# A change to a kernel

A Trainium2 kernel in raw Bass. Each change is traced through the code before it is run; then its result is given, and at the end why.

## The inputs

From the reference program:

~~~python
D_MODEL = 1024
BATCH = 1
SEQ = 512
DEPTH = 1
D_A = 512
HEAD_DIM_A = 128
N_HEADS_A = D_A // HEAD_DIM_A
CHUNK_A = 64
N_HEADS_B = 8
HEAD_DIM_B = 64
D_B = N_HEADS_B * HEAD_DIM_B
IDX_HEADS = 8
IDX_DIM = 64
TOPK_MAX = 256
Q_BLOCK = 128
N_BUCKETS = 32
MAX_DISTANCE = 128
ALPHA = (2 * DEPTH) ** 0.25
BETA = (8 * DEPTH) ** -0.25
LN_EPS = 1e-5
RMS_EPS = 1e-6
SPLITS = [D_A, D_A, D_A, D_A, D_B, D_B, D_B, D_B, IDX_HEADS * IDX_DIM, IDX_DIM, IDX_HEADS, D_MODEL, D_MODEL]
N_IN = sum(SPLITS)
kernel_name = "hgrn2_dsa_gated_hybrid_deepnorm"
_drawn_inputs = setup_inputs
def setup_inputs(seed: int = 0) -> dict:
    key = jax.random.key(seed)
    ks = jax.random.split(key, 12)
    f32 = jnp.float32
    x = jax.random.normal(ks[0], (BATCH, SEQ, D_MODEL), f32)
    w_in = jax.random.normal(ks[1], (DEPTH, D_MODEL, N_IN), f32) * D_MODEL ** -0.5
    b_in = jax.random.normal(ks[2], (DEPTH, N_IN), f32) * 0.02
    w_up_a = jax.random.normal(ks[3], (DEPTH, D_A, D_MODEL), f32) * (D_A ** -0.5) * BETA
    w_up_b = jax.random.normal(ks[4], (DEPTH, D_B, D_MODEL), f32) * (D_B ** -0.5) * BETA
    w_out = jax.random.normal(ks[5], (DEPTH, D_MODEL, D_MODEL), f32) * (D_MODEL ** -0.5) * BETA
    lb_logits = jax.random.normal(ks[6], (DEPTH, D_A), f32) * 0.5
    norm_a_g = 1.0 + 0.02 * jax.random.normal(ks[7], (DEPTH, D_A), f32)
    rel_bias = jax.random.normal(ks[8], (N_BUCKETS, N_HEADS_B), f32) * 0.5
    ln_g = 1.0 + 0.02 * jax.random.normal(ks[9], (DEPTH, D_MODEL), f32)
    ln_b = 0.02 * jax.random.normal(ks[10], (DEPTH, D_MODEL), f32)
    return {"x": x, "w_in": w_in, "b_in": b_in, "w_up_a": w_up_a, "w_up_b": w_up_b, "w_out": w_out,
            "lb_logits": lb_logits, "norm_a_g": norm_a_g, "rel_bias": rel_bias, "ln_g": ln_g, "ln_b": ln_b}
def setup_inputs(seed=0):
    import zlib
    import numpy as np
    out = dict(_drawn_inputs(seed))
    spreads = {}
    factors = {'b_in': 8.0,
     'w_up_b': 2.876,
     'norm_a_g': 8.0,
     'rel_bias': 8.0,
     'ln_g': 2.845,
     'ln_b': 2.92}
    for name, (base, spread) in spreads.items():
        noise = np.random.default_rng([zlib.crc32(name.encode()), seed]).standard_normal(out[name].shape)
        drawn = base * np.exp(spread * noise) if base else spread * noise
        out[name] = __import__('jax').numpy.asarray(drawn.astype(out[name].dtype))
    for name, factor in factors.items():
        out[name] = (out[name] * factor).astype(out[name].dtype)
    return out
~~~

## The kernel

This version passes the check below. Parts that the changes do not touch are left out, as marked.

~~~python
from contextlib import ExitStack
import numpy as np
import concourse.bass as bass
from concourse import mybir
F32 = mybir.dt.float32
F32R = mybir.dt.float32r
I32 = mybir.dt.int32
ALU = mybir.AluOpType
ACT = mybir.ActivationFunctionType
P = 128
D_MODEL, SEQ, DEPTH = 1024, 512, 1
D_A = D_B = 512
HEADS_A, HEADS_B, HEADS_I = 4, 8, 8
# ... lines 14 to 17 left out
KT = D_MODEL // P
TB = SEQ // P
UW = 256
# ... lines 21 to 28 left out
UNITS = ["kiwi", "qi0", "qi1", "zb0", "zb1", "za0", "za1", "qb0", "kb0", "vb0", "vb1", "qb1", "kb1",
         "ia0", "ia1", "fa0", "fa1", "qa0", "qa1", "ga0", "ga1", "ga2", "ga3",
         "gb0", "gb1", "up0", "gb2", "up1", "gb3", "up2", "up3"]
NMAIN = len(UNITS)
# ... lines 33 to 36 left out
WKI = 64 + HEADS_I
NPROJ = [sum(n != "kiwi" and not n.startswith("up") for n in UNITS[:u]) for u in range(NMAIN + 1)]
DOTS = [(b, h) for b in range(1, TB) for h in range(HEADS_I)]
ITEMS = [(b, 4 * g + h) for g in range(2) for b in range(TB) for h in range(4)]
GROUPS = [(g, b) for g in range(2) for b in range(TB)]
QK0 = len(DOTS)
TREE0 = QK0 + len(ITEMS)
# ... lines 44 to 50 stand in the diff
LO_FROM = {19: 73}
SLOTS = {8: 2, 9: 0, 10: 1, 11: 2, 12: 0, 13: 1, 14: 2, 17: 2}
Q_DOTS = 4 * 3
Q_ITEM = [39 + 2 * (i // 2) if i < 16 else 55 + 4 * ((i - 16) // 2) // 3 for i in range(len(ITEMS))]
Q_ATTEND = [Q_ITEM[4 * (i // 4) + 3] + (4 if i < 16 else 3) for i in range(len(ITEMS))]
Q_GROUP = [Q_ATTEND[4 * n + 3] + 1 for n in range(len(GROUPS))]
# ... lines 57 to 63 stand in the diff
FIRST = ((0, 1), (1, 2), (2, 4), (4, 6), (6, 8))
WARM = 8
DMA_SCRATCH, CONST_BYTES, ALIGNED = 4096, 128, 6144
FAR_COPIES = [sum(b >= 2 and h % 4 < 2 for b, h in ITEMS[:i + 1]) for i in range(len(ITEMS))]
# ... lines 68 to 73 left out
def hybrid_kernel(nc, x_t, x_tok, w_units, w_kiwi, b_cols, b_ia, b_vb, lb_cols, g_cols, rel_bias,
                  ln_g, ln_b, one_hot, ident, causal, tree_masks, out):
    with ExitStack() as ctx:
        def sb(name, shape, dt=F32, stack=ctx):
            return stack.enter_context(nc.sbuf_tensor(name, shape, dt))
        def sem(name):
            return ctx.enter_context(nc.semaphore(name))
        sb("align", [P, (ALIGNED - DMA_SCRATCH - CONST_BYTES) // 4])
        x_hi, x_lo = (sb(n, [P, KT, SEQ], F32R) for n in ("x_hi", "x_lo"))
        w_raw = sb("w_raw", [P, 2, KT * UW])
        w_parts, x_raw, gate_a, x_res = [], [], [], []
        for n in ("hi", "lo"):
# ... lines 86 to 95 left out
            sb(f"over_{n}", [P, 3 * KT * UW])
        w_hi, w_lo = w_parts
# ... lines 98 to 100 left out
        with ExitStack() as s:
            with ExitStack() as s2:
# ... lines 103 to 109 stand in the diff
            with ExitStack() as s2:
                relus = sb("relus", [P, 2, SEQ], stack=s2)
            q_lo_23 = sb("q_lo_23", [P, 2, SEQ], F32R, s)
            v_b = sb("v_b", [P, TB, D_B], stack=s)
            with ExitStack() as s2:
                kiwi_raw = sb("kiwi_raw", [P, KT, WKI], stack=s2)
                kiwi_hi, kiwi_lo = (sb(n, [P, KT, WKI], F32R, s2) for n in ("kiwi_hi", "kiwi_lo"))
# ... lines 117 to 124 left out
        with ExitStack() as s:
# ... lines 126 to 138 left out
            att = sb("att", [P, 2, TB, SEQ], stack=s)
            with ExitStack() as s2:
                sq_hi, sq_lo = (sb(n, [P, 2, SEQ], F32R, s2) for n in ("sq_hi", "sq_lo"))
            far = sb("far", [P, 4, 2, SEQ // 2], stack=s)
# ... lines 143 to 169 left out
        bias = sb("bias", [P, 2 * NMAIN])
# ... lines 171 to 177 left out
        prob_sum, prob_rcp = sb("prob_sum", [P, 4]), sb("prob_rcp", [P, 4])
        stats, aggr, rstd = sb("stats", [P, TB, 2, 6]), sb("aggr", [P, TB, 2]), sb("rstd", [P, TB, 2])
# ... lines 180 to 185 stand in the diff
        t5_row = nc.dram_tensor("t5_row", [HEADS_B, T5W], F32).ap()
# ... lines 187 to 193 stand in the diff
        k_hi_done, q_hi_done, wi_done, kiwi_out, k_twice = (
            sem(n) for n in ("k_hi_done", "q_hi_done", "wi_done", "kiwi_out", "k_twice"))
# ... lines 196 to 206 left out
        hi_done, lo_done, lo_dve = sem("hi_done"), sem("lo_done"), sem("lo_dve")
        part_done = sem("part_done")
        proj_out = [sem(f"proj_out{j}") for j in range(2)]
        log_full, log_out = sem("log_full"), [sem(f"log_out{j}") for j in range(2)]
        turn_full, turn_out = sem("turn_full"), [sem(f"turn_out{j}") for j in range(2)]
        pv_done, recur_done = sem("pv_done"), sem("recur_done")
# ... lines 213 to 219 left out
        reset_set, far_f_done, far_done = sem("reset_set"), sem("far_f_done"), sem("far_done")
        dist_end, dist_done = sem("dist_end"), sem("dist_done")
        att_zero, att_done = sem("att_zero"), sem("att_done")
        fac_done, qk_done = sem("fac_done"), sem("qk_done")
        sq_hi_done, sq_done, sq_lo_done = (sem(n) for n in ("sq_hi_done", "sq_done", "sq_lo_done"))
# ... lines 225 to 230 stand in the diff
        def unit_width(u):
            return WKI if u < NMAIN and UNITS[u] == "kiwi" else UW
        def raw(u):
            return kiwi_raw if u == 0 else w_raw[:, u % 2, :].rearrange("p (k n) -> p k n", k=KT)
        def slot(u):
            return SLOTS.get(u, (u + 1) % 2 if 8 < u < 17 else u % 2)
# ... lines 237 to 249 left out
        def wait_split_target(eng, u):
            if u == 8:
                for i in range(2):
                    wait_proj_out(eng, "zb1", i)
                return
            gb3, up2, up3 = (UNITS.index(n) for n in ("gb3", "up2", "up3"))
            last = {NMAIN: gb3, NMAIN + 1: gb3, NMAIN + 2: up2, NMAIN + 3: up3}.get(u)
            if last is None:
                last = max([v for v in range(1, u) if slot(v) == slot(u)], default=0)
            if last >= 1:
                eng.wait_ge(part_done, parts(JOINT.get(last, last), 1))
        def parts(u, i):
            return 2 * u + i if u > 1 else 1 + i if u else 3
# ... lines 263 to 279 stand in the diff
            return [j for j in range(len(FIRST)) if FIRST[j][0] == k]
        def wait_proj_out(eng, name, i):
            eng.wait_ge(proj_out[i], NPROJ[UNITS.index(name)] + 1)
        def wait_log_out(eng, idx):
            eng.wait_ge(log_out[idx % 2], idx // 2 + 1)
        def wait_turn_out(eng, idx):
            eng.wait_ge(turn_out[idx % 2], idx // 2 + 1)
        def wait_tree_out(eng, p):
            wait_log_out(eng, TREE0 + NTREE * (p + 1) - 2)
            wait_log_out(eng, TREE0 + NTREE * (p + 1) - 1)
        def wait_lvl_multiplied(eng, p, lv):
            eng.wait_ge(log_full, TREE0 + NTREE * p + TREE.index(("lv", lv)) + 1)
# ... lines 292 to 297 left out
        def rows(h):
            return slice(64 * (h % 2), 64 * (h % 2) + 64)
# ... lines 300 to 307 left out
        def queries(b):
            return slice(b * P, b * P + P)
        def wait_products(eng, p, lv):
            eng.wait_ge(qk_done, 11 * p + min(2 * lv, 11))
# ... lines 312 to 318 stand in the diff
            return tile.rearrange("p (n w) -> p n w", w=2 * h)
        def strided(base, dims):
            return bass.AP(base.tensor, base.offset, [list(base.ap[0])] + dims)
        def forget_tiles(p):
            return (dec_1, log_1) if p else (dec, k_c)
        def att_blocks(a):
            return strided(att[:, a, 0, 0:P], [[SEQ + P, TB], [1, P]])
# ... lines 326 to 329 left out
        def wait_dist(eng, p, lv):
            eng.wait_ge(dist_done, 6 * p + lv)
# ... lines 332 to 349 left out
        def _(sp):
            def load_half(u, a):
                c = slice(a * KT // 2 * UW, (a + 1) * KT // 2 * UW)
                sp.dma_start(w_raw[:, u % 2, c], w_units[u - 1][:, c]).then_inc(w_in[u % 2][a], 16)
            def both_halves(g):
                for i in range(2):
                    wait_proj_out(sp, f"qb{g}", i)
                    for h in (4 * g + 2 * i, 4 * g + 2 * i + 1):
                        for tile in (q_hi(h), q_lo(h)):
                            sp.dma_start(tile[rows(h + 1), :].bitcast(F32), tile[rows(h), :].bitcast(F32)).then_inc(q_twice[g][i], 16)
            for k in range(KT):
                sp.dma_start(x_tile(k), x_t[:, k, :]).then_inc(x_in[k], 16)
# ... lines 362 to 370 stand in the diff
            sp.dma_start(bias[:], b_cols).then_inc(early_in, 16)
            sp.dma_start(id_sb[:], ident).then_inc(early_in, 16)
            for u in range(3, NU):
                wait_lo(sp, u - 2, 4)
                if u == 21:
                    wait_lvl_multiplied(sp, 0, 4)
# ... lines 377 to 405 left out
        def _(pe):
# ... lines 407 to 410 left out
            def wait_piece(u, k):
                if k % 2 == 0:
                    wait_lo(pe, u, k // 2 + 1)
            def wait_bank(u, i):
                pe.wait_ge(proj_out[i], 1 if u == 3 else NPROJ[u])
            def quarter_f(u, i, j):
# ... lines 417 to 419 left out
                for k in range(4 * j, 4 * j + 4):
                    if i == 0:
                        wait_piece(u, k)
                    mm = split_product(proj_bank[i][:], w_hi[:, slot(u), k, c], w_lo[:, slot(u), k, c],
                                       x_hi[:, k, :], x_lo[:, k, :], k == 0, k == KT - 1)
                if j == 1:
                    mm.then_inc(part_done, 1)
            def opening():
                def queries_product(u, i, k):
# ... lines 429 to 447 stand in the diff
                def kiwi(k):
                    if k % 4 == 0:
                        pe.wait_ge(kiwi_hi_done, k // 4 + 1)
                    wait_piece(0, k)
                    return split_product(kiwi_bank[0:WKI, :], kiwi_hi[:, k, :], kiwi_lo[:, k, :],
                                         x_hi[:, k, :], x_lo[:, k, :], k == 0, k == KT - 1)
# ... lines 454 to 466 left out
            def quarter_joint(u, n):
# ... lines 468 to 470 left out
                dst, two = proj_bank[t % 2][:].rearrange("p (s n) -> p s n", s=2), slice(slot(u), slot(u) + 2)
                for k in range(4 * j, 4 * j + 4):
# ... lines 473 to 475 left out
                    mm = split_product(dst, x_hi[:, k, queries(t)], x_lo[:, k, queries(t)],
# ... lines 477 to 479 left out
            def turn_wi():
                pe.wait_ge(wi_done, 1)
                pe.wait_ge(early_in, 32)
                for t in range(TB):
                    mm = nc.tensor.transpose(turn_bank[0][:, t * HEADS_I:(t + 1) * HEADS_I], wi_t[:, queries(t)],
# ... lines 485 to 488 left out
            def quarter_up(u, i, j):
# ... lines 490 to 499 left out
                for k in range(4 * j, 4 * j + 4):
                    if i == 0:
                        wait_piece(u, k)
                    mm = split_product(up_bank[fill % 4][:], w_hi[:, slot(u), k, c], w_lo[:, slot(u), k, c],
                                       o_hi[:, k, :], o_lo[:, k, :], k % 4 == 0, k % 4 == 3)
                if j == 1:
                    mm.then_inc(part_done, 1)
            def log_slot(idx):
                if idx >= 2:
                    wait_log_out(pe, idx - 2)
# ... lines 510 to 525 stand in the diff
                if b == 0 and h % 2 == 0:
                    pe.wait_ge(q_twice[h // 4][h // 2 % 2], 16 * 4)
                    wait_proj_out(pe, f"kb{h // 4}", h // 2 % 2)
                n = (b + 1) * P
                nc.tensor.matmul(dst[:, 0:n], q_hi(h)[:, queries(b)], k_hl(h)[:, 0:n], start=True, stop=False)
                nc.tensor.matmul(dst[:, 0:n], q_lo(h)[:, queries(b)], k_hl(h)[:, 0:n],
                                 start=False, stop=True).then_inc(log_full, 1)
            def turn_probs(i):
# ... lines 534 to 537 left out
                for c in range(b + 1):
                    mm = nc.tensor.transpose(turn_bank[i % 2][:, queries(c)], prob[:, i % 4, queries(c)], id_sb[:])
                mm.then_inc(turn_full, 1)
            def attend(i):
# ... lines 542 to 549 left out
                for c in range(b + 1):
                    for e in range(2):
                        mm = nc.tensor.matmul(out_bank[n % 2][rows(e), queries(h % 4 // 2)],
# ... lines 553 to 557 left out
            def tree(p, n):
# ... lines 559 to 561 left out
                if kind == "diag":
# ... lines 563 to 565 left out
                    for a in range(2):
                        for t in range(TB):
                            c = (a * TB + t) * 32
                            for i in range(0, P, 32):
                                block = slice(t * P + i, t * P + i + 32)
                                mm = nc.tensor.matmul(dst[i:i + 32, c:c + 32], k_a[:, 2 * p + a, block],
                                                      q_a[:, 2 * p + a, block], start=True, stop=True)
                elif kind == "lv":
# ... lines 574 to 577 left out
                    for a in range(2):
                        for t in range(TB):
# ... lines 580 to 593 left out
                                    parts = [(key[:, 32 * i:32 * i + 32], query[:, 16 * i:16 * i + 16], 32 * i, 0)
                                             for i in range(4)]
# ... lines 596 to 618 stand in the diff
                for s in range(TB):
                    mm = nc.tensor.matmul(bank[:, s * P:SEQ], v_a[:, s, queries(h)], att[:, h % 2, s, s * P:SEQ],
                                          start=(s == 0), stop=(s == TB - 1), skip_group_check=True)
                mm.then_inc(recur_done, 1)
            def mean_square(h):
                i = len(ITEMS) + h
# ... lines 625 to 638 stand in the diff
                for i in items_at(q - 2):
# ... lines 640 to 645 stand in the diff
                    if q == Q_TREE[h // 2] + 9:
                        recur(h)
                    if q == Q_TREE[h // 2] + 10:
                        mean_square(h)
            pe.wait_ge(pool_set, 1)
            for n in range(WARM):
                nc.tensor.matmul(turn_bank[1][:, 0:P], ones_sb[:], ones_sb[:], start=True, stop=True)
# ... lines 653 to 663 left out
            for half in range(2):
                wait_lo(pe, NMAIN + 2 * half + 1, 4)
                for t in range(TB):
                    bank = y_bank[half][t]
# ... lines 668 to 673 left out
                    for k in range(KT):
# ... lines 675 to 677 left out
                        if half == 0:
                            mm = split_product(bank[:], *m, x_hi[:, k, :], x_lo[:, k, :], k == 0, k == KT - 1)
                        else:
                            mm = split_product(bank[:].rearrange("p (s n) -> p s n", s=2), *m,
                                               w_hi[:, 0:2, k, :], w_lo[:, 0:2, k, :], k == 0, k == KT - 1)
                    mm.then_inc(y_full, 1)
        @block.scalar
        def _(act):
            def round_tiles(u, k, done):
                nc.scalar.activation(split_target(u, kiwi_hi, x_hi, w_hi)[:, k, :], raw(u)[:, k, :],
                                     ACT.Copy).then_inc(done, 1)
            def split_first(j):
                act.wait_ge(first_in[j], 16)
# ... lines 691 to 697 stand in the diff
                    wait_split_target(act, u)
                round_tiles(u, slice(4 * a, 4 * a + 4), hi_done)
            def round_x(k):
                act.wait_ge(x_in[k], 16)
                nc.scalar.activation(x_hi[:, k, :], x_tile(k), ACT.Copy).then_inc(x_hi_done, 1)
            def leave_bank(u, i):
# ... lines 704 to 710 left out
                func, b_col = ACT.Identity, bias[:, c:c + 1]
                if kind == "ki":
                    nc.scalar.activation(k_hi2[0:64, :], kiwi_bank[0:64, :], ACT.Identity,
                                         bias=bias[0:64, c:c + 1]).then_inc(k_hi_done, 1)
                    nc.scalar.activation(wi_t, kiwi_bank[64:WKI, :], ACT.Identity,
# ... lines 716 to 724 stand in the diff
                        act.wait_ge(row_out, 16)
                    if name == "kb0" and i == 0:
                        act.wait_ge(t5_done, 2)
                    for h in (2 * tile, 2 * tile + 1):
                        nc.scalar.activation((q_hi if kind == "qb" else k_hl)(h)[rows(h), :], proj_bank[i][rows(h), :],
                                             ACT.Identity, bias=bias[rows(h), c:c + 1]).then_inc(qk_hi_done, 1)
                    return
                elif kind in ("zb", "za"):
                    n = 2 * (u - UNITS.index("zb0")) + i
                    if n == 0:
                        act.wait_ge(x_lo_done, KT)
                    nc.scalar.activation(gate_tiles(n, 1)[:, 0, :], proj_bank[i][:], ACT.Sigmoid, bias=b_col).then_inc(z_sig, 1)
                    return
                elif kind in ("fa", "qa"):
                    dst = (cum if kind == "fa" else q_a)[:, tile, :]
                    if name == "fa0" and i == 0:
                        act.wait_ge(pen_done, TB - 1)
                elif kind == "ga":
                    dst = gate_tiles(tile, 1)[:, 0, :]
# ... lines 744 to 746 left out
                else:
                    dst, func = g_b[:, tile % 4, :], ACT.Sigmoid
                    if tile == 0:
                        act.wait_ge(branch_a, HEADS_A)
                    elif tile >= 4:
                        act.wait_ge(mix_done, tile - 3)
                nc.scalar.activation(dst, proj_bank[i][:], func, bias=b_col).then_inc(proj_out[i], 1)
            def relu(i):
                b, h = DOTS[i]
                act.wait_ge(log_full, i + 1)
# ... lines 757 to 763 stand in the diff
                wait_log_out(act, QK0 + i)
                if i >= 4:
                    act.wait_ge(rcp_done, i // 2 - 1)
                n = (b + 1) * P
                nc.scalar.activation(prob[:, i % 4, 0:n], prob[:, i % 4, 0:n], ACT.Exp,
                                     bias=nmax[:, i % 4:i % 4 + 1], scale=-1.0,
# ... lines 770 to 823 left out
            def tree_copy(p, n):
# ... lines 825 to 829 left out
                bank = log_bank[idx % 2]
                if p:
                    act.wait_ge(recur_done, 2)
                else:
                    act.wait_ge(att_zero, 1)
                if kind == "lv" and m == 0:
                    for odd in range(2):
                        src = bank[64 * odd:64 * odd + 64, 0:4 * 64].rearrange("p (a t n) -> p a t n", a=2, t=TB // 2)
                        base = att[0:64, 0, odd, odd * P + 64:odd * P + P]
                        ins = nc.scalar.activation(strided(base, [[TB * SEQ, 2], [2 * (SEQ + P), TB // 2], [1, 64]]),
                                                   src, ACT.Copy)
                elif kind == "lv":
                    h = LEVELS[m]
                    for row, col in ((0, 0), (64, 32)):
                        keys = slice(row, row + h)
# ... lines 845 to 861 stand in the diff
                    act.wait_ge(att_zero, 1)
                for i in range(0, P, 32):
                    block = strided(att[i:i + 32, 0, 0, i:i + 32], [[TB * SEQ, 2], [SEQ + P, TB], [1, 32]])
                    nc.scalar.activation(block, att_d[i:i + 32], ACT.Copy).then_inc(att_done, 1)
            def squares(h):
                act.wait_ge(recur_done, h + 1)
                if h >= 2:
                    act.wait_ge(branch_a, h - 1)
                nc.scalar.activation(square[:, h % 2, :], out_bank[h % 2][:], ACT.Square).then_inc(sq_done, 1)
                nc.scalar.activation(sq_hi[:, h % 2, :], out_bank[h % 2][:], ACT.Square).then_inc(sq_hi_done, 1)
            def inverse_rms(h):
                i = len(ITEMS) + h
                act.wait_ge(turn_full, i + 1)
                nc.scalar.activation(square[:, h % 2, :], turn_bank[i % 2][:], ACT.Ln,
                                     bias=eps[:, 0:1]).then_inc(turn_out[i % 2], 1)
# ... lines 877 to 882 left out
            def side(q):
# ... lines 884 to 905 left out
                        tree_copy(p, n)
                for p in range(2):
# ... lines 908 to 913 stand in the diff
                for p in range(2):
                    if q == Q_TREE[p] + 8:
                        expand(p)
                for h in range(HEADS_A):
                    if q == Q_TREE[h // 2] + 9:
                        squares(h)
                    if q == Q_TREE[h // 2] + 10:
                        inverse_rms(h)
            nc.scalar.preload_act_table_set("sigmoid_and_others")
            for k in range(KT):
# ... lines 924 to 931 stand in the diff
            nc.scalar.activation(ones_r[:], ones_sb[:], ACT.Copy).then_inc(ones_done, 1)
            act.wait_ge(early_in, 32)
            for q in range(4 * NMAIN):
# ... lines 935 to 984 left out
        def _(dve):
# ... lines 986 to 1003 left out
            def turn_t5(h):
                dve.wait_ge(t5_in, 16)
                src = t5_turned[:, h:h + 4, 2 * P - 1:2 * P]
                nc.vector.tensor_copy(t5[:, h:h + 4, :], strided(src, [[2 * P, 4], [-1, 2 * P]])).then_inc(t5_done, 1)
            def leave_bank(u, i):
                name = UNITS[u]
                kind = name[:2]
                if name == "kiwi" and i == 0:
                    dve.wait_ge(k_hi_done, 1)
                    dve.wait_ge(wi_done, 1)
                    nc.vector.scalar_tensor_tensor(out=k_lo2[0:64, :], in0=kiwi_bank[0:64, :],
                                                   scalar=bias[0:64, 2 * u:2 * u + 1], in1=k_hi2[0:64, :].bitcast(F32),
                                                   op0=ALU.add, op1=ALU.subtract).then_inc(kiwi_out, 1)
                    dve.wait_ge(kiwi_out, 1)
                    nc.vector.tensor_copy(k_lo2[64:P, :], k_lo2[0:64, :]).then_inc(k_twice, 1)
# ... lines 1019 to 1030 stand in the diff
                    if name == "qb0" and i == 1:
                        dve.wait_ge(relu_used, len(DOTS))
                    for e in range(2):
                        h = 2 * tile + e
                        dve.wait_ge(qk_hi_done, hi_before + e + 1)
                        hi = (q_hi if kind == "qb" else k_hl)(h)[rows(h), :]
                        lo = q_lo(h)[rows(h), :] if kind == "qb" else k_hl(h)[rows(h + 1), :]
                        ins = nc.vector.scalar_tensor_tensor(out=lo, in0=proj_bank[i][rows(h), :],
                                                             scalar=bias[rows(h), c:c + 1], in1=hi.bitcast(F32),
                                                             op0=ALU.add, op1=ALU.subtract)
                    ins.then_inc(proj_out[i], 1)
# ... lines 1042 to 1185 left out
            def level_products(p, lv):
# ... lines 1187 to 1199 left out
                    return
                nc.vector.tensor_tensor(groups(k_c[:, ring, :], h)[:, :, 0:h], v[:, :, 0:h], k[:, :, 0:h],
# ... lines 1202 to 1208 stand in the diff
                dve.wait_ge(log_full, idx + 1)
                if kind == "diag":
                    if p:
                        dve.wait_ge(att_done, 4)
                    else:
                        dve.wait_ge(att_zero, 1)
                    mask = strided(masks_sb[:, 16 * (len(LEVELS) - 2):], [[0, 2 * TB], [1, 32]])
                    nc.vector.copy_predicated(att_d[:].rearrange("p a t n -> p (a t) n"), mask,
                                              strided(bank[:], [[32, 2 * TB], [1, 32]])).then_inc(log_out[idx % 2], 1)
                    return
                before = ("lv", m - 1) if m > 2 else ("diag", 0)
                wait_log_out(dve, TREE0 + NTREE * p + TREE.index(before))
# ... lines 1221 to 1224 left out
            def square_lo(h):
                dve.wait_ge(sq_done, h + 1)
                dve.wait_ge(sq_hi_done, h + 1)
                nc.vector.tensor_tensor(sq_lo[:, h % 2, :], square[:, h % 2, :], sq_hi[:, h % 2, :].bitcast(F32),
                                        ALU.subtract).then_inc(sq_lo_done, 1)
            def gate_branch_a(h):
# ... lines 1231 to 1234 left out
                root = square[:, h % 2, :]
                nc.vector.tensor_tensor(root, out_bank[h % 2][:], root, ALU.mult).then_inc(out_out[h % 2], 1)
# ... lines 1237 to 1247 stand in the diff
                done = lo_dve if u else kiwi_lo_done
                nc.vector.tensor_tensor(split_target(u, kiwi_lo, x_lo, w_lo)[:, k, :], raw(u)[:, k, :],
                                        split_target(u, kiwi_hi, x_hi, w_hi)[:, k, :].bitcast(F32),
                                        ALU.subtract).then_inc(done, 1)
# ... lines 1252 to 1362 left out
                if m is not None:
                    merge(m)
# ... lines 1365 to 1371 stand in the diff
                split_lo(0, j)
            dve.wait_ge(early_in, 32)
            for q in range(4 * NMAIN):
# ... lines 1375 to 1404 left out
        def _(pool):
# ... lines 1406 to 1439 left out
            def far_factors(p):
                pool.wait_ge(seg_decay, 5 * (p + 1))
                for n, (dst, x, y) in enumerate(((far_f[:, 2, :, 1:2], far_f[:, 2, :, 2:3], far_g[:, :, 2:3]),
# ... lines 1443 to 1447 left out
                    nc.gpsimd.tensor_tensor(dst, x, y, ALU.mult).then_inc(far_f_done, 1)
            def clear_att():
                pool.wait_ge(cum_done, 4)
                pool.wait_ge(k_done, 4)
                nc.gpsimd.memset(att_d[:], 0.0)
                for a in range(2):
# ... lines 1454 to 1460 stand in the diff
                                split_lo(u, piece)
                if q == Q_ITEM[0] - 1:
                    bias_and_penalty(0)
                    bias_and_penalty(1)
                for i in items_at(q):
                    if i + 2 < len(ITEMS):
# ... lines 1467 to 1502 left out
        kind = name[:2]
# ... lines 1504 to 1534 left out
~~~

## The check

Each version is built for the chip and then run in the instruction-level simulator with its race detector on. The run must end, and the outputs must be finite and agree with the reference within bounds. A version can fail by a data race, a semaphore race, a deadlock, NaN or inf, wrong values, a read of memory that it has not written, or a refusal by the build. The simulator fills memory that was never written with NaN and refuses most reads of bytes that still belong to an earlier tile. The race detector takes semaphore waits and drains, with what follows from them, as order. Queue order serves between TensorE's matmuls and transposes, except in the row-tile case below; on another engine it does not order a compute instruction's write after an earlier compute instruction's read, whatever the distance. It also counts as data races, when nothing orders them, two engines on one PSUM bank and 32-partition quadrant, reads included; two matmuls from different row tiles of one tiling mode into one bank and quadrant; and two Pool instructions in which different Q7 cores both read or both write the same 16 partitions, the cores being counted from each operand's start partition. A wait on an engine's compute instruction covers its earlier compute instructions. Most reads of SBUF or PSUM bytes last written under another tensor's name are refused, padding included.

## Change 1, to the kernel above

~~~diff
--- before.py
+++ after.py
@@ -44,7 +44,7 @@
 N_CONSTS = 6
 T5W = 3 * P
 TREE = [("diag", 0), ("lv", 0), ("lv", 1), ("lv", 2), ("lv", 3), ("lv", 4),
-        ("lv", 5), ("lv", 6), ("128", 0), ("256", 0), ("256", 1)]
+        ("lv", 5), ("lv", 6), ("256", 0), ("256", 1)]
 NTREE = len(TREE)
 JOINT = {UNITS.index(n + "0"): UNITS.index(n + "1") for n in ("vb", "ia")}
 EARLY_HI = {9: 30, 10: 32, 13: 46, 14: 48, 17: 61, 18: 65, 19: 69}
@@ -57,7 +57,8 @@
 Q_PREP = (64, 68)
 Q_NEAR = (72, 81)
 Q_TREE = (73, 83)
-TREE_AT = (0, 1, 2, 2, 4, 4, 6, 6, 7, 7, 7)
+TREE_AT = (0, 1, 2, 2, 4, 4, 6, 6, 7, 7), (1, 1, 2, 2, 4, 4, 6, 6, 7, 7)
+FAR_AT = 7
 Q_MERGE = Q_TREE[1] + 11
 LO_DVE = tuple(range(Q_PREP[0] // 4 + 1, Q_MERGE // 4 + 2))
 ROUNDS = TOPK // 8
@@ -103,7 +104,7 @@
                 k_hi2, k_lo2 = (sb(n, [P, SEQ], F32R, s2) for n in ("k_hi2", "k_lo2"))
             q_lo_01 = sb("q_lo_01", [P, 2, SEQ], F32R, s)
             with ExitStack() as s2:
-                q_hl = sb("q_hl", [P, HEADS_I, SEQ], F32R, s2)
+                q_hi4, q_lo4 = (sb(n, [P, HEADS_I // 2, SEQ], F32R, s2) for n in ("q_hi4", "q_lo4"))
             q_hi_g1, q_lo_g1 = (sb(n, [P, 4, SEQ], F32R, s) for n in ("q_hi_g1", "q_lo_g1"))
             score = {b: sb(f"score{b}", [P, (b + 1) * P], stack=s) for b in range(1, TB)}
             wi_t = score[TB - 1][64:WKI, :]
@@ -180,6 +181,7 @@
         ps = [ctx.enter_context(nc.psum_tensor(f"bank{i}", [P, 512], F32)) for i in range(8)]
         proj_bank, log_bank, turn_bank, out_bank = ps[0:2], ps[2:4], ps[4:6], ps[6:8]
         kiwi_bank = out_bank[0]
+        dots_bank = log_bank + out_bank
         first_bank = proj_bank, (out_bank[1], turn_bank[1])
         up_bank = log_bank + turn_bank
         y_bank = [out_bank + proj_bank, log_bank + turn_bank]
@@ -187,7 +189,8 @@
         x_in = [sem(f"x_in{k}") for k in range(KT)]
         w_in = [[sem(f"w_in{j}_{a}") for a in range(2)] for j in range(2)]
         first_in = [sem(f"first_in{j}") for j in range(len(FIRST))]
-        second_in, second_hi_done = [sem(f"second_in{j}") for j in range(KT // 2)], sem("second_hi_done")
+        second_in = [sem(f"second_in{j}") for j in range(len(FIRST))]
+        second_hi_done, second_lo_done = sem("second_hi_done"), sem("second_lo_done")
         early_in = sem("early_in")
         kiwi_hi_done, kiwi_lo_done, first_hi_done, first_lo_done = (
             sem(n) for n in ("kiwi_hi_done", "kiwi_lo_done", "first_hi_done", "first_lo_done"))
@@ -225,6 +228,7 @@
         rms_done, branch_a, ones_done = (sem(n) for n in ("rms_done", "branch_a", "ones_done"))
         o_hi_done, o_lo_done = sem("o_hi_done"), sem("o_lo_done")
         mix_done, m_hi_done, m_lo_done = (sem(n) for n in ("mix_done", "m_hi_done", "m_lo_done"))
+        mid_full, mid_out = sem("mid_full"), sem("mid_out")
         y_full, y_aggr = sem("y_full"), sem("y_aggr")
         ln_log, ln_rstd, y_done = sem("ln_log"), sem("ln_rstd"), sem("y_done")
         rounds = topk_rounds()
@@ -263,17 +267,15 @@
         def wait_lo(eng, u, n):
             if u == 0:
                 eng.wait_ge(kiwi_lo_done, n)
-            elif u == 1:
-                eng.wait_ge(first_lo_done, len(FIRST))
+            elif u < 3:
+                eng.wait_ge((first_lo_done, second_lo_done)[u - 1], len(FIRST))
             elif u in LO_DVE:
                 eng.wait_ge(lo_dve, 4 * LO_DVE.index(u) + n)
             else:
-                eng.wait_ge(lo_done, 4 * (u - 2 - sum(d < u for d in LO_DVE)) + n)
+                eng.wait_ge(lo_done, 4 * (u - 3 - sum(d < u for d in LO_DVE)) + n)
         def wait_hi(eng, u, j):
             if u == 0:
                 eng.wait_ge(kiwi_hi_done, j // 2 + 1)
-            elif u == 2:
-                eng.wait_ge(second_hi_done, j + 1)
             else:
                 eng.wait_ge(hi_done, 2 * (u - 3) + j // 2 + 1)
         def first_piece(k):
@@ -312,7 +314,7 @@
         def wait_factors(eng, p, lv):
             eng.wait_ge(fac_done, 11 * p + min(2 * lv, 11))
         def tree_at(q):
-            return [(p, n) for p in range(2) for n in range(NTREE) if Q_TREE[p] + TREE_AT[n] == q]
+            return [(p, n) for p in range(2) for n in range(NTREE) if Q_TREE[p] + TREE_AT[p][n] == q]
         def flat(ap):
             return ap.rearrange("p a t -> p (a t)")
         def groups(tile, h):
@@ -362,9 +364,7 @@
                 for j in first_piece(k):
                     c = slice(FIRST[j][0] * UW, FIRST[j][1] * UW)
                     sp.dma_start(w_raw[:, 1, c], w_units[0][:, c]).then_inc(first_in[j], 16)
-                if k % 2 == 0:
-                    c = slice(k * UW, k * UW + 2 * UW)
-                    sp.dma_start(w_raw[:, 0, c], w_units[1][:, c]).then_inc(second_in[k // 2], 16)
+                    sp.dma_start(w_raw[:, 0, c], w_units[1][:, c]).then_inc(second_in[j], 16)
             for a in range(2):
                 k = slice(a * KT // 2, (a + 1) * KT // 2)
                 sp.dma_start(flat(kiwi_raw[:, k, :]), w_kiwi[:, k.start * WKI:k.stop * WKI]).then_inc(kiwi_in[a], 16)
@@ -429,19 +429,16 @@
                     c, dst = slice(i * P, i * P + P), first_bank[u - 1][i][:]
                     if (u, i) == (1, 0):
                         pe.wait_ge(x_hi_done, k + 1)
+                    if i == 0:
                         for j in first_piece(k):
-                            pe.wait_ge(first_hi_done, j + 1)
-                    elif i == 0:
-                        wait_hi(pe, 2, k // 2)
+                            pe.wait_ge((first_hi_done, second_hi_done)[u - 1], j + 1)
                     nc.tensor.matmul(dst, w_hi[:, slot(u), k, c], x_hi[:, k, :], start=(k == 0), stop=False)
                     if (u, i) == (1, 0):
                         pe.wait_ge(x_lo_done, k + 1)
                     nc.tensor.matmul(dst, w_hi[:, slot(u), k, c], x_lo[:, k, :], start=False, stop=False)
-                    if (u, i) == (1, 0):
+                    if i == 0:
                         for j in first_piece(k):
-                            pe.wait_ge(first_lo_done, j + 1)
-                    elif i == 0:
-                        wait_piece(2, k)
+                            pe.wait_ge((first_lo_done, second_lo_done)[u - 1], j + 1)
                     mm = nc.tensor.matmul(dst, w_lo[:, slot(u), k, c], x_hi[:, k, :], start=False, stop=(k == KT - 1))
                     if k == KT - 1:
                         mm.then_inc(part_done, 1)
@@ -510,16 +507,23 @@
                 return log_bank[idx % 2]
             def dots(i):
                 b, h = DOTS[i]
-                dst = log_slot(i)
+                pair = [dots_bank[(i + e) % 4] for e in range(2)]
                 if i == 0:
-                    for name in ("qi0", "qi1"):
-                        wait_proj_out(pe, name, 0)
-                        wait_proj_out(pe, name, 1)
                     pe.wait_ge(k_twice, 2)
+                if b == 1:
+                    wait_proj_out(pe, f"qi{h // 4}", h // 2 % 2)
+                if i == 2:
+                    wait_proj_out(pe, "qi1", 0)
+                if i >= 4:
+                    wait_log_out(pe, i - 4)
+                    wait_log_out(pe, i - 3)
                 n = (b + 1) * P
-                nc.tensor.matmul(dst[:, 0:n], q_hl[:, h, queries(b)], k_hi2[:, 0:n], start=True, stop=False)
-                nc.tensor.matmul(dst[:, 0:n], q_hl[:, h, queries(b)], k_lo2[:, 0:n],
-                                 start=False, stop=True).then_inc(log_full, 1)
+                for n_term, (q, k) in enumerate(((q_hi4, k_hi2), (q_lo4, k_hi2), (q_hi4, k_lo2))):
+                    for e in range(2):
+                        mm = nc.tensor.matmul(pair[e][:, 0:n], q[rows(e), h // 2, queries(b)], k[rows(e), 0:n],
+                                              start=(n_term == 0), stop=(n_term == 2))
+                        if n_term == 2:
+                            mm.then_inc(log_full, 1)
             def scores(i):
                 b, h = ITEMS[i]
                 dst = log_slot(QK0 + i)
@@ -596,23 +600,26 @@
                             for keys, later, row, col in parts:
                                 mm = nc.tensor.matmul(dst[row:row + keys.shape[-1], c + col:c + col + later.shape[-1]],
                                                       keys, later, start=True, stop=True)
-                elif kind == "128":
-                    pe.wait_ge(far_done, 6 * p + 4)
-                    for a in range(2):
-                        for t in range(2):
-                            mm = nc.tensor.matmul(dst[:, queries(2 * a + t)], far[:, 0, a, queries(t)],
-                                                  far[:, 1, a, queries(t)], start=True, stop=True)
                 else:
                     pe.wait_ge(far_done, 6 * p + 6)
                     for t in range(2):
                         mm = nc.tensor.matmul(dst[:, t * 256:t * 256 + 256], far[:, 2, m, queries(t)],
                                               far[:, 3, m, :], start=True, stop=True)
                 mm.then_inc(log_full, 1)
+            def mid_blocks(p):
+                wait_turn_out(pe, len(ITEMS) + 2 * p - 2)
+                pe.wait_ge(far_done, 6 * p + 4)
+                for a in range(2):
+                    for t in range(2):
+                        mm = nc.tensor.matmul(turn_bank[0][:, queries(2 * a + t)], far[:, 0, a, queries(t)],
+                                              far[:, 1, a, queries(t)], start=True, stop=True)
+                mm.then_inc(mid_full, 1)
             def recur(h):
                 bank = out_bank[h % 2]
                 pe.wait_ge(att_done, 4 * (h // 2 + 1))
                 pe.wait_ge(out_out[h % 2], len(GROUPS) // 2 + h // 2)
                 wait_tree_out(pe, h // 2)
+                pe.wait_ge(mid_out, h // 2 + 1)
                 if h == 0:
                     wait_proj_out(pe, "ia1", 0)
                     wait_proj_out(pe, "ia1", 1)
@@ -625,14 +632,15 @@
                 pe.wait_ge(ones_done, 1)
                 pe.wait_ge(sq_lo_done, h + 1)
                 wait_turn_out(pe, i - 2)
+                pe.wait_ge(mid_out, h // 2 + 1)
                 nc.tensor.matmul(turn_bank[i % 2][:], ones_r[:], sq_hi[:, h % 2, :], start=True, stop=False)
                 nc.tensor.matmul(turn_bank[i % 2][:], ones_r[:], sq_lo[:, h % 2, :], start=False,
                                  stop=True).then_inc(turn_full, 1)
             def side(q):
                 if q == Q_DOTS:
                     turn_wi()
-                for i in range(2 * (q - Q_DOTS), 2 * (q - Q_DOTS) + 2):
-                    if 0 <= i < len(DOTS):
+                for i in (2 * (q - Q_DOTS), 2 * (q - Q_DOTS) + 2):
+                    if 0 <= i < len(DOTS) and q % 2 == 0:
                         dots(i)
                 for i in attends_at(q):
                     attend(i)
@@ -640,6 +648,9 @@
                     turn_probs(i)
                 for i in items_at(q):
                     scores(i)
+                for p in range(2):
+                    if q == Q_TREE[p] + FAR_AT:
+                        mid_blocks(p)
                 for p, n in tree_at(q):
                     tree(p, n)
                 for h in range(HEADS_A):
@@ -691,7 +702,7 @@
                 round_tiles(1, slice(*FIRST[j]), first_hi_done)
             def split_second(j):
                 act.wait_ge(second_in[j], 16)
-                round_tiles(2, slice(2 * j, 2 * j + 2), second_hi_done)
+                round_tiles(2, slice(*FIRST[j]), second_hi_done)
             def split_hi(u, a):
                 act.wait_ge(w_in[u % 2][a], 16 * ((u - 1) // 2))
                 if a == 0:
@@ -716,9 +727,8 @@
                                          bias=bias[64:WKI, c:c + 1]).then_inc(wi_done, 1)
                     return
                 elif kind == "qi":
-                    for h in (2 * tile, 2 * tile + 1):
-                        nc.scalar.activation(q_hl[rows(h), h, :], first_bank[u - 1][i][rows(h), :], ACT.Identity,
-                                             bias=bias[rows(h), c:c + 1]).then_inc(q_hi_done, 1)
+                    nc.scalar.activation(q_hi4[:, tile, :], first_bank[u - 1][i][:], ACT.Identity,
+                                         bias=b_col).then_inc(q_hi_done, 1)
                     return
                 elif kind in ("qb", "kb"):
                     if name == "qb0" and i == 0:
@@ -757,7 +767,7 @@
                 if i >= 2:
                     act.wait_ge(relu_used, i - 1)
                 n = (b + 1) * P
-                nc.scalar.activation(relus[:, i % 2, 0:n], log_bank[i % 2][:, 0:n], ACT.Relu,
+                nc.scalar.activation(relus[:, i % 2, 0:n], dots_bank[i % 4][:, 0:n], ACT.Relu,
                                      scale=QSCALE).then_inc(log_out[i % 2], 1)
             def softmax_exp(i):
                 b, h = ITEMS[i]
@@ -845,17 +855,24 @@
                         src = bank[keys, :].rearrange("p (a t n) -> p a t n", a=2, t=TB)[:, :, :, col:col + h]
                         base = att[keys, 0, 0, row + h:row + 2 * h]
                         ins = nc.scalar.activation(strided(base, [[TB * SEQ, 2], [SEQ + P, TB], [1, h]]), src, ACT.Copy)
-                elif kind == "128":
-                    for a in range(2):
-                        ins = nc.scalar.activation(
-                            strided(att[:, a, 0, P:2 * P], [[2 * (SEQ + P), 2], [1, P]]),
-                            bank[:, 2 * a * P:2 * a * P + 2 * P].rearrange("p (t n) -> p t n", t=2), ACT.Copy)
                 else:
                     ins = nc.scalar.activation(att[:, m, 0:2, 2 * P:SEQ],
                                                bank[:].rearrange("p (t n) -> p t n", t=2), ACT.Copy)
                 ins.then_inc(log_out[idx % 2], 1)
+            def mid_copies(p):
+                act.wait_ge(mid_full, p + 1)
+                if p:
+                    act.wait_ge(recur_done, 2)
+                else:
+                    act.wait_ge(att_zero, 1)
+                for a in range(2):
+                    ins = nc.scalar.activation(
+                        strided(att[:, a, 0, P:2 * P], [[2 * (SEQ + P), 2], [1, P]]),
+                        turn_bank[0][:, 2 * a * P:2 * a * P + 2 * P].rearrange("p (t n) -> p t n", t=2), ACT.Copy)
+                ins.then_inc(mid_out, 1)
             def expand(p):
                 wait_tree_out(act, p)
+                act.wait_ge(mid_out, p + 1)
                 if p:
                     act.wait_ge(recur_done, 2)
                 else:
@@ -908,6 +925,9 @@
                     for lv in range(1, 7):
                         if q == Q_TREE[p] + (-1, -1, 1, 2, 3, 4)[lv - 1]:
                             level_factors(p, lv)
+                for p in range(2):
+                    if q == Q_TREE[p] + FAR_AT:
+                        mid_copies(p)
                 for p, n in tree_at(q):
                     if TREE[n] != ("lv", 0):
                         tree_copy(p, n)
@@ -924,8 +944,7 @@
                 round_x(k)
                 for j in first_piece(k):
                     split_first(j)
-                if k % 2 == 0:
-                    split_second(k // 2)
+                    split_second(j)
             act.dma_start(rel_sb[:], rel_bias).then_inc(table_in, 16)
             act.dma_start(hot_sb[:], one_hot).then_inc(table_in, 16)
             act.wait_ge(pool_set, 1)
@@ -1019,12 +1038,11 @@
                     nc.vector.tensor_copy(k_hi2[64:P, :], k_hi2[0:64, :]).then_inc(k_twice, 1)
                 elif kind == "qi":
                     c = 2 * u + i
-                    for h in (4 * int(name[2]) + 2 * i, 4 * int(name[2]) + 2 * i + 1):
-                        dve.wait_ge(q_hi_done, h + 1)
-                        ins = nc.vector.scalar_tensor_tensor(
-                            out=q_hl[rows(h + 1), h, :], in0=first_bank[u - 1][i][rows(h), :], scalar=bias[rows(h), c:c + 1],
-                            in1=q_hl[rows(h), h, :].bitcast(F32), op0=ALU.add, op1=ALU.subtract)
-                    ins.then_inc(proj_out[i], 1)
+                    tile = 2 * int(name[2]) + i
+                    dve.wait_ge(q_hi_done, tile + 1)
+                    nc.vector.scalar_tensor_tensor(out=q_lo4[:, tile, :], in0=first_bank[u - 1][i][:], scalar=bias[:, c:c + 1],
+                                                   in1=q_hi4[:, tile, :].bitcast(F32), op0=ALU.add,
+                                                   op1=ALU.subtract).then_inc(proj_out[i], 1)
                 elif kind in ("qb", "kb"):
                     c, tile = 2 * u + i, 2 * int(name[2]) + i
                     hi_before = 4 * (2 * (tile // 2) + (kind == "kb")) + 2 * i
@@ -1202,7 +1220,7 @@
                                         ALU.mult).then_inc(qk_done, 1)
             def tree_place(p, n):
                 kind, m = TREE[n]
-                if kind in ("128", "256") or (kind == "lv" and m < 2):
+                if kind == "256" or (kind == "lv" and m < 2):
                     return
                 idx = TREE0 + NTREE * p + n
                 bank = log_bank[idx % 2]
@@ -1237,11 +1255,11 @@
                 dve.wait_ge(out_out[h % 2], len(GROUPS) // 2 + h // 2 + 1)
                 nc.vector.scalar_tensor_tensor(out=z_a[:, h, :], in0=root, scalar=g_a[:, h:h + 1], in1=z_a[:, h, :],
                                                op0=ALU.mult, op1=ALU.mult).then_inc(branch_a, 1)
-            def split_first(j):
-                dve.wait_ge(first_hi_done, j + 1)
+            def split_first(u, j):
+                dve.wait_ge((first_hi_done, second_hi_done)[u - 1], j + 1)
                 k = slice(*FIRST[j])
-                nc.vector.tensor_tensor(w_lo[:, 1, k, :], raw(1)[:, k, :], w_hi[:, 1, k, :].bitcast(F32),
-                                        ALU.subtract).then_inc(first_lo_done, 1)
+                nc.vector.tensor_tensor(w_lo[:, slot(u), k, :], raw(u)[:, k, :], w_hi[:, slot(u), k, :].bitcast(F32),
+                                        ALU.subtract).then_inc((first_lo_done, second_lo_done)[u - 1], 1)
             def split_lo(u, j):
                 wait_hi(dve, u, j)
                 k = slice(2 * j, 2 * j + 2)
@@ -1365,7 +1383,8 @@
             for k in range(KT):
                 split_x(k)
                 for j in first_piece(k):
-                    split_first(j)
+                    split_first(1, j)
+                    split_first(2, j)
             for j in range(KT // 2):
                 if j % 2 == 0:
                     round_kiwi(j // 2)
@@ -1454,7 +1473,7 @@
                     ins = nc.gpsimd.memset(att_blocks(a), 0.0)
                 ins.then_inc(att_zero, 1)
             def side(q):
-                for u in range(2, NMAIN + 1):
+                for u in range(3, NMAIN + 1):
                     if u not in LO_DVE:
                         for piece in range(4):
                             if q == hi_quarter(u) + (0, 1, 1, 2)[piece]:
~~~

### Trace

1. Hunks in order.
- `TREE` loses `("128", 0)`; `NTREE` goes 11 to 10.
- `TREE_AT` becomes one tuple per pass, `FAR_AT = 7` is new, and pass 1's `diag` moves from offset 0 to 1.
- `q_hl` becomes `q_hi4`, `q_lo4`, `[P, 4, SEQ]` each.
- `dots_bank = log_bank + out_bank`.
- `second_in` has 5 entries; `second_lo_done`, `mid_full`, `mid_out` are new.
- `wait_lo` counts unit 2 apart from `lo_done`; `wait_hi` loses its u = 2 branch.
- `tree_at` reads the per-pass tuple.
- SP and ScalarE move unit 2 in `FIRST` pieces.
- The PE opening waits per piece.
- `dots` works on a pair of heads with three terms.
- `mid_blocks`/`mid_copies` use `turn_bank[0]`; `recur`, `mean_square`, `expand` wait on `mid_out`.
- `relu` reads `dots_bank[i % 4]`.
- VectorE splits units 1 and 2; Pool starts at unit 3.

2. Unit 2 pieces. `first_piece(k)` gives j = 0,1,2,3,4 at k = 0,1,2,4,6. SP's load and ScalarE's `split_second(j)` both sit inside that loop, so five loads meet five waits of 16, each on its own semaphore. PE waits `second_hi_done` and `second_lo_done` at j+1 for the same k; k = 3 lies in piece (2,4), already waited at k = 2. VectorE's `split_first(2, j)` waits `second_hi_done` j+1. ScalarE runs `round_x`, `split_first`, `split_second` in that order and VectorE follows the same order, so no cycle forms.

3. Is `w_raw` half 0 reused too early? Unit 4's load calls `wait_lo(sp, 2, 4)`, now `second_lo_done >= 5`. Each of those subtractions waited for the ScalarE rounding of its piece, so both readers are finished. `w_in[0]` still starts at 16 for unit 4. This closes.

4. `lo_done`: Pool now starts with u = 3, and the formula gives 4*(3-3)+n = n. Units in `LO_DVE` start at 64//4+1 = 17 and are still subtracted. Nothing printed still calls `wait_hi` with u = 2, and its removed branch is not needed.

5. Query tiles. ScalarE writes `q_hi4[:, tile, :]` over 128 partitions with one increment per tile; VectorE waits `q_hi_done >= tile+1` and then reads the same bank, so the two engines never share it unordered. `scalar_tensor_tensor` has one PSUM input and one SBUF input, which is legal. Two tiles of 4*SEQ fill the bytes of the old 8*SEQ. Head h sits at rows(h), tile h//2; `dots` reads `q[rows(e), h // 2]` with h even, the right rows. `k_hi2` and `k_lo2` hold the keys in both halves, the upper halves covered by `k_twice >= 2`. Nothing unwritten is read.

6. The product: old terms were (q_hi+q_lo)k_hi and (q_hi+q_lo)k_lo. The new one omits q_lo·k_lo, a product of two residuals, as the kernel's other three-part products seem to. Values should stay within bounds, though top-k selection leaves a slight margin of doubt.

7. Pair scheduling: q = 12 gives i = 0,2; q = 14 gives 4,6; q = 22 gives 20,22. All 24 heads are covered. Banks: i = 0 uses `log_bank[0:2]`, i = 2 uses `out_bank[0:2]`, i = 4 the log banks again. Head i+e lands in bank (i+e)%4, which `relu(i)` reads as `i % 4`.

8. First use of `out_bank`: bank 0 is `kiwi_bank`. VectorE's kiwi read waited for both ScalarE reads and precedes `k_twice`, which PE waited for at i = 0. Bank 1 is `first_bank[1][0]`, freed by `wait_proj_out(pe, "qi1", 0)` at i = 2 (`proj_out[0] >= 2`). Reuse: i = 4 waits `log_out[0] >= 1` and `log_out[1] >= 1`, relus 0 and 1, the readers of those banks. At the end, `scores(0)` and `scores(1)` wait relus 22 and 23, so the later `attend` finds `out_bank` drained, since relu 22 and 23 were the last readers there. Whether the left-out t5 product touches an out bank is not printed.

9. Row tiles: e = 0 contracts partitions 0–63 and e = 1 partitions 64–127, so two row tiles run together. Do they share a bank? i is even, so even banks receive only e = 0 and odd banks only e = 1. No bank sees both. The last-term increments of `log_full` come from both tiles: could `relu(i)`, waiting i+1, be met by e = 1's? The Trainium skill's TensorE page states that matmuls start and end in program order even across concurrent row tiles, so the count names the right one. A stricter reading by the detector remains a small risk.

10. Could `dots` deadlock? At q = 14 the pairs need relus 0..3; before, `dots(4)` and `dots(5)` needed relus 2 and 3 there. At q = 16 `dots(10)` needs 6 and 7, as `dots(9)` needed 7. The demands at these quarters are equal, and the products arrive no later.

11. Tree indices: `TREE0` = 24+32 = 56; pass 0 uses 56..65 and pass 1 uses 66..75. PE waits idx-2 before each fill, so increments of one `log_out` by ScalarE and VectorE stay in turn. `wait_tree_out` waits 64,65 and 74,75, one per bank. `mid_blocks` increments `mid_full`, so `log_full` still equals idx+1.

12. `mid_blocks(0)` at q = 80 waits turn index 30, the last user of `turn_bank[0]`: `turn_probs` ends near q = 67. `mean_square(0)`, index 32, comes at q = 83 and waits `mid_out >= 1`. `mid_blocks(1)` at q = 90 waits index 32, released by `inverse_rms(0)`; `mean_square(2)` at q = 93 waits index 32 and `mid_out >= 2`. `up_bank` contains this bank, but up0 starts at q = 100. Bank use closes.

13. `att`: `mid_copies` waits `att_zero`, or for pass 1 `recur_done >= 2`, before overwriting; `recur` waits `mid_out`. The target blocks (rows 0 and 2 at the next 128 columns) are disjoint from the 256 copy. Is `far` overwritten for pass 1 before PE has read it? Those producer waits are left out; but any of them that counts a later tree product covers `mid_blocks`, which PE issues before both `256` products of the pass.

14. Cycle at q = 80 or 90: ScalarE runs `mid_copies` before the `256` copies, and PE issues `mid_blocks` before those products. PE needs `far_done` 6p+4, which the old `128` product at the same quarter needed. No new wait points backwards.

15. Pass 1 `diag` at q = 84 shares the quarter with lv0. PE issues index 66 then 67, waiting 64 and 65, long done. VectorE's place waits `att_done >= 4`, from `expand(0)` at q = 81. lv1 at q = 85 waits 66. ScalarE waiting for lv0 needs only PE, which needs no VectorE place in that quarter. No cycle shows.

16. Weighing: no fault found. The riskiest new access is the row-tiled `dots` write into `out_bank`, closed by the `k_twice` and `wait_proj_out(pe, "qi1", 0)` waits and by the parity of banks. The doubts left are the detector's view of `log_full` across row tiles and the left-out lines. The forecast is a pass.

Verdict before the run: it passes the check (chance of passing: 80 in 100).

### Result

The version passed the check. It also gave the right result on a Trainium2 chip.

## Why change 1 passed

A near version failed with a data race:

~~~text
PsumBankConflict: PSUM bank conflict (core 0): PE WRITE(bank7) and the earlier Activation READ(bank7) both use PSUM bank 7, partitions 0-31, and nothing orders them: the earlier instruction is Activation instruction #28 and engine PE is only synchronized with Activation instructions through #26.
Prior Instruction I-3221 : ACT Activation wait:S[part_done]>=4 out=[dt.float32r@q_hi4_set+1024:[[2048, 128], [1, 512]]] in=[dt.float32@bank7_set:[[512, 128], [1, 512]], dt.float32@bias_set+4:[[62, 128], [1, 1]], 1, 0] func=ActivationFunctionType.Identity  update:S[q_hi_done]++1
[cut]
~~~

From that version to this one:

~~~diff
--- before.py
+++ after.py
@@ -511,6 +511,8 @@
                 if i == 0:
                     pe.wait_ge(k_twice, 2)
-                if b == 1 and h % 2 == 0:
+                if b == 1:
                     wait_proj_out(pe, f"qi{h // 4}", h // 2 % 2)
+                if i == 2:
+                    wait_proj_out(pe, "qi1", 0)
                 if i >= 4:
                     wait_log_out(pe, i - 4)
~~~

The weakest place is the first use of `out_bank` by `dots`. `dots_bank = log_bank + out_bank` makes the pair at i = 2 write bank6 and bank7, and bank7 is also `first_bank[1][0]`, from which ScalarE and then VectorE take unit `qi1`, i = 0.

The query wait at i = 2 (h = 2) is only `qi0`, bank 1: `proj_out[1] >= 1`. It covers query tile 1 and says nothing of tile 2. The line that holds is `wait_proj_out(pe, "qi1", 0)` under `if i == 2:`, that is `proj_out[0] >= 2`. VectorE raises it with its own read of bank7, after `dve.wait_ge(q_hi_done, tile + 1)`, so both readers are finished.

The near version lacked that line. Its message names a PE write to bank7 against an Activation read that writes `q_hi4_set+1024`, which is tile 2 (2 × 512). Its own wait on `qi1`, 0 came only at i = 4. The other differing line is inert: i is always even, so `h % 2 == 0` always holds.

The rule is in the message and in the Trainium skill's PSUM page: two engines on one bank and quadrant must be ordered. That page describes real collisions, so the near version could give wrong data or a collision error on a chip; no chip run of it is shown.

The trace in hindsight. Step 8 decided the case: it found that bank7 is `first_bank[1][0]` and named the wait at i = 2, with `proj_out[0] >= 2`, as what frees it; step 5 supplied the order between the two readers. The bank parity in step 9 recounts correctly, and the pass settles its doubt about `log_full` across row tiles, as it settles step 6's margin on the dropped q_lo·k_lo product for these inputs.

Step 13 rested on left-out producer waits of `far`, and step 15 on the left-out place where ScalarE copies lv0; step 8 left the t5 product's bank open. The run met no fault at any of these.

To carry over. When a product is spread over more PSUM banks, list for each added bank its last earlier readers and check that a wait before the first write there covers them; a wait for the product's operands need not.
